# A change to a kernel

A Trainium2 kernel in Tile. Each change is traced through the code before it is run; then its result is given, and at the end why.

## The inputs

From the reference program:

~~~python
D_MODEL = 1024
BATCH = 1
SEQ = 256
DEPTH = 2
M_HEADS = 4
M_HEAD_DIM = 256
M_WIDTH = M_HEADS * M_HEAD_DIM
M_CHUNK = 128
CONV_WIDTH = 5
ATT_SLOTS = 8
ATT_HEAD_DIM = 64
ATT_PATTERNS = ((128, 1), (512, 4), (2048, 16))
N_PATTERNS = 3
ATT_HEADS = ATT_SLOTS * N_PATTERNS
ATT_WIDTH = ATT_HEADS * ATT_HEAD_DIM
ATT_OUT = ATT_SLOTS * ATT_HEAD_DIM
D_FF = -(-8 * D_MODEL // (3 * 256)) * 256
DN_ALPHA = (2 * DEPTH) ** 0.25
DN_BETA = (8 * DEPTH) ** -0.25
LN_EPS = 1e-5
NEG = -1e30
IN_SECTIONS = (2 * M_WIDTH, M_WIDTH, M_WIDTH, 4 * M_HEADS, 3 * ATT_WIDTH, 2 * D_MODEL)
N_IN = sum(IN_SECTIONS)
SSM_HEAD_DIM = 64
SSM_HEADS = D_MODEL // SSM_HEAD_DIM
SSM_WIDTH = SSM_HEADS * SSM_HEAD_DIM
SSM_GROUPS = 2
SSM_STATE = 128
SSM_CONV = 7
SSM_CHUNK = 128
ATTN_HEAD_DIM = 64
ATTN_HEADS = D_MODEL // ATTN_HEAD_DIM
ATTN_KV_HEADS = ATTN_HEADS // 4
ATTN_WIDTH = ATTN_HEADS * ATTN_HEAD_DIM
KV_WIDTH = ATTN_KV_HEADS * ATTN_HEAD_DIM
WINDOW = 128
ATTN_BLOCK = 128
def setup_inputs(seed=0):
    out = dict(first_inputs(seed))
    for name, value in second_inputs(seed + 1).items():
        if name != "x":
            out[name + "_2"] = value
    return out
def setup_inputs(seed=0):
    import zlib
    import numpy as np
    out = dict(_drawn_inputs(seed))
    spreads = {}
    factors = {'conv_w': 3.649,
     'conv_b': 64.0,
     'gn_w': 32.603,
     'b_ada': 3.549,
     'conv_b_2': 3.745,
     'attn_sink_2': 8.0,
     'ffn_conv_b_2': 8.0}
    for name, (base, spread) in spreads.items():
        noise = np.random.default_rng([zlib.crc32(name.encode()), seed]).standard_normal(out[name].shape)
        drawn = base * np.exp(spread * noise) if base else spread * noise
        out[name] = __import__('jax').numpy.asarray(drawn.astype(out[name].dtype))
    for name, factor in factors.items():
        out[name] = (out[name] * factor).astype(out[name].dtype)
    return out
~~~

## The kernel

This version passes the check below. Parts that the changes do not touch are left out, as marked.

~~~python
# ... lines 1 to 4 stand in the diff
from concourse import mybir
from concourse._compat import with_exitstack
F32 = mybir.dt.float32
F32R = mybir.dt.float32r
AF = mybir.ActivationFunctionType
ALU = mybir.AluOpType
AX = mybir.AxisListType
P = 128
T = 256
D = 1024
# ... lines 15 to 18 left out
LN_EPS = 1e-5
# ... lines 20 to 25 left out
C_ID, C_TU, C_TL, C_MK = 0, 128, 256, 384
# ... lines 27 to 34 left out
EARLY = [("m_o", 0, 0), ("m_v", 0, 0), ("m_o", 0, 1), ("m_v", 0, 1), ("a_v", 0, 0)]
def mixer1_chunks(l):
    out = []
    if l == 0:
        out += [d + (0,) for d in EARLY] + [d + (1,) for d in EARLY[:3]]
    for hp in range(2):
        if l == 0:
            out += [("m_v", l, 1, 1)] * hp
        else:
            out += [(nm, l, hp, kh) for nm in ("m_o", "m_v") for kh in range(2)]
        for h in (2 * hp, 2 * hp + 1):
            for kh, nm in enumerate(("m_q", "m_k")):
                out += [(nm, l, h)] + [("a_v", l, h, kh)] * (h < 3 and (l, h, kh) != (0, 0, 0))
# ... lines 48 to 52 left out
    out += [("w_o", l, hf, kh) for hf in range(2) for kh in range(2)]
    return out
def ffn1_chunks(l):
    out = [("w13p", l, kh) for kh in range(2)] + [("w13", l, f) for f in range(2, NF)]
    out += [("w2", l, c) for c in range(11)]
    return out
def mixer2_chunks(l):
    out = [("zp", l, kh) for kh in range(2)]
# ... lines 61 to 65 left out
def ffn2_chunks(l):
    out = [("upp", l, kh) for kh in range(2)] + [("up", l, f) for f in range(2, NF)]
# ... lines 68 to 71 left out
def spread(main, extra, first, last):
    out = list(main[:first])
    n, m, done = last - first, len(extra), 0
    for i in range(first, last):
        out.append(main[i])
        while done < m * (i + 1 - first) // n:
            out.append(extra[done])
            done += 1
    return out + list(main[last:])
def make_plan():
    first = [("ada", 0, SEC[n], q) for q in range(4) for n in ("sc1", "sh1")]
    plan = []
    for l in range(DEPTH):
        m1 = spread(mixer1_chunks(l), ada_chunks(l, ["g1", "sc2", "sh2"]), 20, 46)
        plan += m1 if l else (first[:2] + m1[:2] + first[2:4] + m1[2:3] + first[4:6] + m1[3:5] +
                                 first[6:] + m1[5:])
        nxt = ada_chunks(l + 1, ["sc1", "sh1"]) if l + 1 < DEPTH else []
        plan += spread(ffn1_chunks(l), ada_chunks(l, ["g2"]) + nxt, 2, 26)
    for l in range(DEPTH):
        plan += mixer2_chunks(l) + ffn2_chunks(l)
    return plan
APART = [("w13p", l, kh) for l in range(DEPTH) for kh in range(2)] + [("upp", l, 0) for l in range(DEPTH)]
# ... lines 94 to 100 left out
def host_arrays(inp):
    w = {k: np.ascontiguousarray(v) for k, v in inp.items()}
    plan = make_plan()
    ws = np.empty((len(plan), P, 2048), np.float32)
# ... lines 105 to 117 left out
    for i, d in enumerate(plan):
# ... lines 119 to 181 left out
        ws[i] = o
# ... lines 183 to 201 left out
    perm = np.concatenate([r(0, T, 2), r(1, T, 2)])
    bt = np.empty((8, P, 2, 512), np.float32)
    for tt in range(2):
        qi = perm[tt * P:(tt + 1) * P]
        for g, (win, dil) in enumerate(PATTERNS):
            kj = perm if g == 0 else qi
# ... lines 208 to 222 left out
    res = {
        "x": w["x"].reshape(2, P, D).transpose(1, 0, 2), "c": w["c"].reshape(8, P).T, "crow": w["c"].reshape(1, D), "ws": ws, "pv1": pv1, "pv2": pv2,
# ... lines 225 to 229 left out
def two_blocks_kernel(ctx: ExitStack, tc: tile.TileContext, a: dict, out: bass.AP, stop=None):
    nc = tc.nc
    V, S, G, PE = nc.vector, nc.scalar, nc.gpsimd, nc.tensor
    plan = make_plan()
    cp = ctx.enter_context(tc.tile_pool(name="const", bufs=1))
# ... lines 235 to 243 left out
    def tmp(shape, name, dt=F32, bufs=None, parts=P):
        tp, shared = cur["tp"], cur["shared"]
        size = 4 * int(np.prod(shape))
        if size > 256:
            size = next(z for z in shared if z >= size)
            return tp.tile([parts] + list(shape), dt, tag=f"s{size}", name=name, bufs=shared[size])
        return tp.tile([parts] + list(shape), dt, tag=f"t{size}", name=name, bufs={128: 4, 256: 9}.get(size, 8))
    def bank(name):
        return sm.tile([P, 512], F32, tag="sm", name=name)
    def lbank(name):
        return lin.tile([P, 512], F32, tag="lin", name=name)
    cst = cp.tile([P, N_CST], F32, name="cst")
    x = cp.tile([P, 2, D], F32, name="xres")
    for tt in range(2):
        nc.sync.dma_start(x[:, tt], a["x"][:, tt])
    crow = tmp([D], "crow")
    trow = tmp([D], "trow")
    c1 = tmp([D], "crow1", parts=1)
    S.dma_start(c1, a["crow"])
    S.dma_start(cst[:, :P], a["cst"][:, :P])
    ident = cst[:, C_ID:C_ID + P]
# ... lines 265 to 271 left out
    halves_ = tmp([P], "halves", parts=1)
    V.memset(halves_, 0.5)
# ... lines 274 to 277 left out
    for l in range(DEPTH):
        pv1.append(cp.tile([P, a["pv1"].shape[2]], F32, name=f"pv1_{l}"))
        pv2.append(cp.tile([P, a["pv2"].shape[2]], F32, name=f"pv2_{l}"))
        rw2.append(cp.tile([P, 80], F32, name=f"rw2_{l}"))
    S.dma_start(pv1[0], a["pv1"][0])
    def late_params():
        nc.sync.dma_start(cst[:, P:], a["cst"][:, P:])
        nc.sync.dma_start(cact, a["c"])
        tc0 = cp.tile([P, 8], F32, name="tc0")
        S.activation(tc0, cact, AF.Tanh, scale=0.5)
        V.scalar_tensor_tensor(tc0, tc0, 1.0, cact, ALU.add, ALU.mult)
        V.tensor_scalar(cact, tc0, 0.5, None, ALU.mult)
        nc.sync.dma_start(pv1[1], a["pv1"][1])
        for l in range(DEPTH):
            nc.sync.dma_start(pv2[l], a["pv2"][l])
            nc.sync.dma_start(rw2[l], a["rows2"][l:l + 1, :].to_broadcast([P, 80]))
    def rowbc(l, off, n, tag, bufs):
# ... lines 295 to 306 stand in the diff
    skew = dp.tile([P, 16 * 512], F32, tag="skew", name="skew", bufs=1)
    def rel_table():
        oh = tmp([512], "oh", parts=33)
        rb = tmp([16], "relb", parts=33)
        G.dma_start(oh, a["onehot"])
        G.dma_start(rb, a["relb"])
        ps = bank("rel")
        PE.matmul(ps[0:16, :], rb, oh, start=True, stop=True)
        rt = tmp([512], "rt", parts=16)
# ... lines 316 to 319 left out
    st = {"emitted": 0, "used": 0, "cap": len(plan)}
# ... lines 321 to 323 left out
    def ada_step(d, raw):
        _, l, sec, q = d
        if sec not in (2, 5):
            if q == 0:
                ada[l, sec] = tmp([8], f"adap{sec}", bufs=1)
            for i in range(2):
                ct = 2 * q + i
                src = raw[:, i * D:(i + 1) * D]
                V.tensor_tensor_reduce(src, src, crow, 1.0, pv1[l][:, 136 + sec * 8 + ct:137 + sec * 8 + ct], ALU.mult,
                                       ALU.add, ada[l, sec][:, ct:ct + 1])
# ... lines 334 to 337 left out
        for i in range(2):
            kt = 2 * q + i
            src = raw[:, i * D:(i + 1) * D]
            if kt == 0:
                V.tensor_scalar(acc, src, cact[:, 0:1], None, ALU.mult)
            else:
                V.scalar_tensor_tensor(acc, src, cact[:, kt:kt + 1], acc, ALU.mult, ALU.add)
        if q < 3:
            return
        gt = tmp([D], "grow", bufs=2)
        G.dma_start(gt, a["rows1"][l:l + 1, sec * D:(sec + 1) * D].to_broadcast([P, D]))
        ada[l, sec] = gt
        def spread_rows():
            for hf in range(2):
                ps = bank("adag")
                PE.matmul(ps, ones, acc[:, hf * 512:(hf + 1) * 512], start=True, stop=True)
# ... lines 354 to 360 stand in the diff
            if e[0] == 0:
# ... lines 362 to 368 stand in the diff
        halves = []
        apart = d in APART
        if apart:
            his, los = (big(nm, F32R, (P, 2, 1024)) for nm in ("hib", "lob"))
        for j in range(2):
            src = raw[:, j * 1024:(j + 1) * 1024]
            if apart:
                hi, lo = his[:, j], los[:, j]
# ... lines 377 to 384 stand in the diff
        while st["emitted"] < min(n, st["cap"]):
            emit_load(st["emitted"])
            st["emitted"] += 1
    def cap_at(d):
        st["cap"] = plan.index(d)
    deferred = []
    def defer(n, fn):
        deferred.append([n, fn])
    def tick():
        for e in deferred:
            e[0] -= 1
        while True:
            e = next((e for e in deferred if e[0] <= 0), None)
            if e is None:
# ... lines 399 to 404 left out
    def chunk(*d):
        i = st["used"]
        while plan[i][0] == "ada":
            i += 1
        assert plan[i] == d, (plan[i], d)
        st["used"] = i + 1
        ahead, j = 0, i + 1
        while ahead < LOOKAHEAD and j < len(plan):
            ahead += plan[j][0] != "ada"
            j += 1
        ensure(j)
        return ready.pop(i)
    def mm3(outp, sh, sl, mh, ml, first, last):
        PE.matmul(outp, sh, mh, start=first, stop=False)
        PE.matmul(outp, sh, ml, start=False, stop=False)
        PE.matmul(outp, sl, mh, start=False, stop=last)
    def half_views(half, n):
        return tuple(t_.rearrange("p (k n) -> p k n", n=n) for t_ in half)
    def lin_st(w, u, nk=8):
# ... lines 424 to 426 left out
        for half in w:
            hi, lo = half_views(half, 1024 // nk)
            for c in range(8 // nk):
                if o % 2 == 0:
                    banks.append(lbank("lst"))
                ob = banks[-1][:, (o % 2) * T:(o % 2) * T + T]
                o += 1
                for kt in range(nk):
                    mm3(ob, hi[:, kt, c * P:(c + 1) * P], lo[:, kt, c * P:(c + 1) * P], uh[:, kt, :], ul[:, kt, :],
                        kt == 0, kt == nk - 1)
        return banks
    def mv_part(k, half, tt, u, outs, perm=False, first=0, last=7):
        hi, lo = half_views(half, 512)
        for i in range(2):
            kt = k + i
            sl = []
            for t_ in u:
                v = t_[:, kt, :]
                sl.append(v.rearrange("p (i r) -> p r i", r=2)[:, tt, :] if perm else v[:, tt * P:(tt + 1) * P])
            PE.matmul(outs[tt], sl[0], hi[:, i, :], start=kt == first, stop=False)
            PE.matmul(outs[tt], sl[0], lo[:, i, :], start=False, stop=False)
            PE.matmul(outs[tt], sl[1], hi[:, i, :], start=False, stop=kt == last)
    def lin_mv(ws, u, outs, perm=False):
        run = lambda k, half, tt: mv_part(k, half, tt, u, outs, perm)
        parts = [(k0 + 2 * j, half) for k0, w in ws for j, half in enumerate(w)]
        if len(ws) > 1:
            for tt in range(2):
                for k, half in parts:
                    run(k, half, tt)
        else:
# ... lines 457 to 472 stand in the diff
            ev = tmp([512], "ltv")
            S.activation(ev, outs[tt], AF.Copy)
            for c in range(4):
                PE.transpose(res[c // 2][:, (c % 2) * T + tt * P:(c % 2) * T + (tt + 1) * P], ev[:, c * P:(c + 1) * P],
                             ident)
        return res
    def unit(us, half, tt, act, outs, first, last):
        hi, lo = half_views(half, 512)
        for i, (kt, hf) in enumerate(us):
# ... lines 482 to 485 left out
            PE.matmul(o, sh, lo[:, i, :], start=False, stop=False)
            PE.matmul(o, sl, hi[:, i, :], start=False, stop=kt == last)
    def lin_units(w, us, act, outs, first, last):
        for j, half in enumerate(w):
            for tt in range(2):
                unit(us[2 * j:2 * j + 2], half, tt, act, outs, first, last)
# ... lines 492 to 494 left out
    def pinned():
        traced = nc.cur_bb.bb.instructions
        n0 = len(traced)
        yield
        prev = {}
        for i in traced[n0:]:
            e = i.engine
            if e in engines:
                if e in prev:
                    tc.add_manual_dep(i, prev[e].name, mybir.DependencyInfo(
                        mybir.DependencyClass.NoSync, mybir.DependencyReason.DATA), reason="pinned")
                prev[e] = i
        pins.clear()
        pins.update(prev)
    def load_next():
        st["cap"] = st["emitted"] + 1
        ensure(st["cap"])
    def cross(tail, norm, first):
        ws, act, outs, k0, k1, res, hfs = tail
        parts = [(us[2 * j:2 * j + 2], half) for w, us in ws for j, half in enumerate(w)]
        ln, tr = norm
        u = new_u() if tr else None
        vouts = []
        def head(tt):
            vouts.append(lbank("ltt"))
            for i, half in enumerate(first_w):
                mv_part(2 * i, half, tt, u, vouts)
        with pinned():
            for us, half in parts:
                unit(us, half, 0, act, outs, k0, k1)
# ... lines 525 to 527 left out
            for us, half in parts[:4]:
                unit(us, half, 1, act, outs, k0, k1)
# ... lines 530 to 533 left out
            if tr:
                tr(0, u)
            for us, half in parts[4:]:
                unit(us, half, 1, act, outs, k0, k1)
            if first:
                load_next()
                first_w = [half for d in first for half in chunk(*d)]
            res(hfs[-1], 1)
            ln(1)
            if first:
                head(0)
                tr(1, u)
                head(1)
        st["cap"] = len(plan)
        if first:
            j, k = st["emitted"], 0
            while k < LOOKAHEAD:
                k += plan[j][0] != "ada"
                j += 1
            with tc.issue_after(pins[V.engine]), tc.issue_after(pins[S.engine]):
                ensure(j)
        return u, vouts
    def transpose_to(src, dst, scale, bias, tt):
        tk = slice(tt * P, (tt + 1) * P)
        for g in range(2):
            ps = bank("tr")
            uf = tmp([4, P], "uf")
            for i in range(4):
                ct = 4 * g + i
                PE.transpose(ps[:, i * P:(i + 1) * P], src[:, ct * P:(ct + 1) * P], ident)
            for i in range(4):
                ct = 4 * g + i
                sc, pc = scale[:, ct:ct + 1], ps[:, i * P:(i + 1) * P]
                if bias is None:
                    S.activation(uf[:, i, :], pc, AF.Copy, scale=sc)
                else:
                    S.activation(uf[:, i, :], pc, AF.Identity, scale=sc, bias=bias[:, ct:ct + 1])
            hi, lo = (t_[:, 4 * g:4 * g + 4, tk] for t_ in dst)
            S.activation(hi, uf, AF.Copy)
            V.tensor_tensor(lo, uf, hi.bitcast(F32), ALU.subtract)
# ... lines 574 to 577 left out
    def norm_stats(tt, hf, stats):
        V.bn_stats(stats[:, tt, hf, :], x[:, tt, hf * 512:(hf + 1) * 512])
    def layer_norm(stats, tt, gr=None, br=None):
        mv = tmp([2], "lnmv")
        rs = tmp([1], "lnrs")
        V.bn_aggr(mv, stats[:, tt, :, :].rearrange("p a b -> p (a b)"))
        V.tensor_scalar(rs, mv[:, 1:2], LN_EPS, None, ALU.add)
        powm(rs, rs, 1)
        if gr is None:
            return V.tensor_scalar(x[:, tt, :], x[:, tt, :], mv[:, 0:1], rs, ALU.subtract, ALU.mult)
        else:
            V.scalar_tensor_tensor(x[:, tt, :], x[:, tt, :], mv[:, 0:1], gr, ALU.subtract, ALU.mult)
            for c in (slice(0, 512), slice(512, D)):
                V.scalar_tensor_tensor(x[:, tt, c], x[:, tt, c], rs, br[:, c], ALU.mult, ALU.add)
    def affine(l, which):
        gr = rowbc(l, 6 * D + which * 2 * D, D, "gb", 1)
        for tt in range(2):
            G.tensor_tensor(out=x[:, tt, :], in0=x[:, tt, :], in1=gr, op=ALU.mult)
        br = rowbc(l, 6 * D + which * 2 * D + D, D, "gb", 1)
        for tt in range(2):
            G.tensor_tensor(out=x[:, tt, :], in0=x[:, tt, :], in1=br, op=ALU.add)
    def u_coef(l, half, gb):
        sh, sc = ada[l, 3 * half], ada[l, 3 * half + 1]
        s1 = tmp([8], "us1")
        V.tensor_scalar(s1, sc, 1.0, None, ALU.add)
        if gb is None:
            return s1, sh
        g_, b_ = gb
        b1 = tmp([8], "ub1")
        V.tensor_tensor(b1, b_, s1, ALU.mult)
        V.tensor_tensor(b1, b1, sh, ALU.add)
        s2 = tmp([8], "us2")
        V.tensor_tensor(s2, g_, s1, ALU.mult)
# ... lines 611 to 629 stand in the diff
            V.tensor_scalar(s1, sc[:, c], 1.0, None, ALU.add)
# ... lines 631 to 639 stand in the diff
        y2 = tmp([n], tag + "y2")
        p = tmp([n], tag + "p")
        V.scalar_tensor_tensor(e, xin, -1.0, xin, ALU.mult, ALU.max)
        S.activation(e, e, AF.Exp, scale=-1.0)
        V.tensor_scalar(y, e, 2.0, None, ALU.add)
        V.reciprocal(y, y)
        V.tensor_tensor(y, y, e, ALU.mult)
        V.tensor_tensor(y2, y, y, ALU.mult)
        V.tensor_scalar(p, y2, 2.0 / 17, None, ALU.mult)
# ... lines 649 to 652 left out
    def small_weights(src, n, tag):
        raw = tmp([8 * n], tag + "r", bufs=1)
        hi = tmp([8 * n], tag + "h", F32R, bufs=1)
        lo = tmp([8 * n], tag + "l", F32R, bufs=1)
        nc.sync.dma_start(raw, src)
        S.activation(hi, raw, AF.Copy)
        V.tensor_tensor(lo, raw, hi.bitcast(F32), ALU.subtract)
        return hi.rearrange("p (k n) -> p k n", k=8), lo.rearrange("p (k n) -> p k n", k=8)
    def small_lin(w, u, n):
        hi, lo = w
        zt = bank("smz")
        for kt in range(8):
            mm3(zt[0:n, :T], hi[:, kt, :], lo[:, kt, :], u[0][:, kt, :], u[1][:, kt, :], kt == 0, kt == 7)
        zs_ = tmp([T], "smzs", parts=n)
        V.tensor_copy(zs_, zt[0:n, :T])
        ps = bank("smt")
        for tt in range(2):
            PE.transpose(ps[:, tt * n:(tt + 1) * n], zs_[:, tt * P:(tt + 1) * P], ident[0:n, 0:n])
        return ps
    def conv_silu(ps, nt, cw, cb, ntap, ct0, dst):
        acc = tmp([nt, T], "cacc")
        xin = tmp([nt, T], "cin")
        S.activation(xin, ps.rearrange("p (c t) -> p c t", c=nt), AF.Copy)
        m = ntap // 2
        for c in range(nt):
            src = xin[:, c, :]
            k0 = (ct0 + c) * ntap
            S.activation(acc[:, c, :], src, AF.Identity, scale=cw[:, k0 + m:k0 + m + 1],
                         bias=cb[:, ct0 + c:ct0 + c + 1])
            for j in range(ntap):
                if j == m:
                    continue
                s = j - m
                lo, hi = max(0, -s), min(T, T - s)
                V.scalar_tensor_tensor(acc[:, c, lo:hi], src[:, lo + s:hi + s], cw[:, k0 + j:k0 + j + 1],
                                       acc[:, c, lo:hi], ALU.mult, ALU.add)
# ... lines 689 to 695 stand in the diff
        V.tensor_scalar(gnh, gnw, 0.5, None, ALU.mult)
        z = tmp([2, 16], "zgs")
        z4 = z.rearrange("p t n -> p (t n)").rearrange("p (e x h) -> p e x h", x=2, h=4)
        ls = tmp([16], "ls")
        def gates_a():
            wgt = small_weights(a["wg"][l], 16, "wg")
            bg = rowbc(l, 10 * D, 16, "bg", 1)
            zp = small_lin(wgt, u, 16)
            V.tensor_tensor(z, zp[:, 0:32].rearrange("p (t n) -> p t n", t=2),
# ... lines 705 to 709 left out
            V.scalar_tensor_tensor(ls, ff, 0.0, lp, ALU.min, ALU.subtract)
# ... lines 711 to 715 left out
        def gates_b():
            cu = bank("cum")
# ... lines 718 to 723 left out
            V.tensor_tensor(gg.rearrange("p (e h) -> p e h", h=4), z4[:, :, 0, :],
                            bcum.rearrange("p (e h) -> p e h", h=4), ALU.subtract)
        def gates_c():
            tr = bank("gtr")
            for tt in range(2):
                PE.transpose(tr[0:8, tt * P:(tt + 1) * P], gg[:, tt * 8:tt * 8 + 8], ident)
            gr = tmp([T], "gr8", parts=8)
            V.tensor_copy(gr, tr[0:8, :T])
# ... lines 732 to 738 left out
        def att_values(g, kh):
            if kh == 0 and (l or g):
                avb[:] = [lbank("avl"), lbank("avl")]
            vb = avb
            v = vt[:, g] if g < 2 else vt2
            if l == 0 and g == 0:
                if kh:
                    lin_half(1, chunk("a_v", l, g, 1), u, v, perm=True)
                    va.append(v)
                tick()
                return
            lin_mv([(4 * kh, chunk("a_v", l, g, kh))], u, vb, perm=True)
            tick()
            if kh == 0:
                return
            for tt in range(2):
                S.activation(v[:, tt, :], vb[tt], AF.Copy)
            va.append(v)
# ... lines 757 to 759 left out
        def head(h, qT, kT, v):
            hc = (h % 2) * 256
            s = {}
            def scores():
                sp = bank("ms")
# ... lines 765 to 772 left out
                for d in range(2):
                    for tt in range(2):
                        if d == 0:
                            lo, hi, m0 = (0, 128, 128) if tt == 0 else (0, 256, 0)
                        else:
                            lo, hi, m0 = (0, 256, 256) if tt == 0 else (128, 256, 256)
                        rngs.append((d, tt, lo, hi, m0, 2 * tt + d))
                for d, tt, lo, hi, m0, e in rngs:
                    V.tensor_tensor_reduce(E[:, d, tt, lo:hi], grow[:, d * 4 + h, lo:hi], mk[:, m0:m0 + hi - lo],
                                           -1.0, -2 * NEG, ALU.add, ALU.min, gn[:, e:e + 1])
                for d, tt, lo, hi, m0, e in rngs:
                    S.activation(E[:, d, tt, lo:hi], E[:, d, tt, lo:hi], AF.Exp, scale=-1.0, bias=gn[:, e:e + 1])
                for d, tt, lo, hi, m0, e in rngs:
                    V.tensor_tensor_reduce(E[:, d, tt, lo:hi], E[:, d, tt, lo:hi], sp[:, tt * T + lo:tt * T + hi],
                                           1.0 / 64, 0.0, ALU.mult, ALU.add, den[:, e:e + 1])
                fl = tmp([4], "fl")
                V.tensor_tensor(fl, gn, b4[:, :, h], ALU.subtract)
# ... lines 790 to 800 left out
            def trans():
                tr = bank("mpt")
                for tt in range(2):
                    for c in range(2):
                        PE.transpose(tr[:, c * T + tt * P:c * T + (tt + 1) * P], s["p"][:, tt, c * P:(c + 1) * P],
                                     ident)
                pt = tmp([2, T], "mPT")
                S.activation(pt, tr.rearrange("p (c t) -> p c t", c=2), AF.Copy)
                s["pt"] = pt
            def pv_():
                o = bank("mo")
# ... lines 812 to 816 left out
                mv = tmp([2, 2], "hmv")
                rs = tmp([2], "hrs")
                for tt in range(2):
                    V.bn_stats(stt[:, tt, :], o[:, tt * T:(tt + 1) * T])
                    V.bn_aggr(mv[:, tt, :], stt[:, tt, :])
                V.tensor_scalar(rs, mv[:, :, 1], LN_EPS, None, ALU.add)
                powm(rs, rs, 2)
                hg = tmp([2, T], "hg")
                for tt in range(2):
                    V.tensor_scalar(hg[:, tt, :], o[:, tt * T:(tt + 1) * T], mv[:, tt, 0:1], rs[:, tt:tt + 1],
                                    ALU.subtract, ALU.mult)
                V.scalar_tensor_tensor(hg, oth[:, :, h * 256:(h + 1) * 256], 1.0, hg, ALU.add, ALU.mult)
                s["hg"] = hg
            def fin():
                tr = bank("mht")
                for c in range(2):
                    for tt in range(2):
                        PE.transpose(tr[:, c * T + tt * P:c * T + (tt + 1) * P], s["hg"][:, tt, c * P:(c + 1) * P],
                                     ident)
                for c in range(2):
                    ct = 2 * h + c
                    S.activation(ya[0][:, ct, :], tr[:, c * T:(c + 1) * T], AF.Copy, scale=gnh[:, ct:ct + 1])
                    V.scalar_tensor_tensor(ya[1][:, ct, :], tr[:, c * T:(c + 1) * T], gnh[:, ct:ct + 1],
                                           ya[0][:, ct, :].bitcast(F32), ALU.mult, ALU.subtract)
            for i, fn in enumerate((scores, trans, pv_, fin)):
                defer(1 + i, fn)
        for hp in range(2):
            def o_tail(hp, ob):
                for tt in range(2):
                    S.activation(oth[:, tt, hp * 512:(hp + 1) * 512], ob[tt], AF.Tanh, scale=0.5)
# ... lines 847 to 862 stand in the diff
                        if i != 1:
                            o_tail(i // 2, [dst[i][:, tt, :] for tt in range(2)])
                    gates_a()
                else:
                    tick()
                    tick()
                    lin_half(1, chunk("m_v", 0, 1, 1), u, vs[1])
                    tick()
                v = vs[hp]
            else:
                ob = ob0
                if hp:
                    ob = [lbank("mol"), lbank("mol")]
                    lin_mv([(4 * kh, chunk("m_o", l, hp, kh)) for kh in range(2)], u, ob)
# ... lines 877 to 882 left out
                vb = [lbank("mvl"), lbank("mvl")]
                for kh in range(2):
                    lin_mv([(4 * kh, chunk("m_v", l, hp, kh))], u, vb)
                    tick()
                v = tmp([2, 512], "mv")
                for tt in range(2):
                    S.activation(v[:, tt, :], vb[tt], AF.Copy)
            for h in (2 * hp, 2 * hp + 1):
                qk = []
                for i, nm in enumerate(("m_q", "m_k")):
                    ps, = lin_st(chunk(nm, l, h), u)
                    t_ = tmp([2, T], nm, bufs=2)
                    conv_silu(ps, 2, conv_w, conv_b, 5, 8 * i + 2 * h, t_)
                    qk.append(t_)
# ... lines 897 to 902 left out
        def slots(j, qk):
# ... lines 904 to 907 left out
            def score(i):
                def run():
                    h0 = 64 * i
                    for tt in range(2):
# ... lines 912 to 914 left out
                        sp = bank("as")
# ... lines 916 to 927 left out
            def trans():
                V.reciprocal(r, sums)
                for i in range(2):
                    for b in range(2):
                        tr = bank("apt")
                        for k in range(2):
                            for tt in range(2):
                                PE.transpose(tr[:, k * T + tt * P:k * T + (tt + 1) * P],
                                             s[i, tt][:, (2 * b + k) * P:(2 * b + k + 1) * P], ident)
                        pt = tmp([2, T], "aPT", bufs=4)
                        src = tr.rearrange("p (k t) -> p k t", k=2)
                        if b:
                            S.activation(pt, src, AF.Copy)
                        else:
                            V.tensor_copy(pt, src)
                        s["t", i, b] = pt
            def pv_():
                o = bank("ao")
# ... lines 946 to 951 left out
                for tt in range(2):
                    for i in range(2):
                        e = 2 * tt + i
                        PE.matmul(o[64 * i:64 * i + 64, T + tt * P:T + (tt + 1) * P],
                                  r[:, e:e + 1].to_broadcast([P, 64]), ident, start=True, stop=True)
                rb = tmp([T], "arb")
                S.activation(rb, o[:, T:], AF.Copy)
                os_ = tmp([T], "aos")
                V.tensor_tensor(os_, o[:, :T], rb, ALU.mult)
                src = os_.rearrange("p (r i) -> p r i", r=2)
                dh = yb[0][:, j, :].rearrange("p (i r) -> p r i", r=2)
                dl = yb[1][:, j, :].rearrange("p (i r) -> p r i", r=2)
                S.activation(dh, src, AF.Copy)
                V.tensor_tensor(dl, src, dh.bitcast(F32), ALU.subtract)
            for n_, fn in ((1, score(0)), (2, score(1)), (3, trans), (4, pv_)):
                defer(n_, fn)
        for j in range(4):
            qk = [tmp([2, T], "aqk") for _ in range(3)]
            for g in range(3):
                ps, = lin_st(chunk("a_qk", l, j, g), u)
                src = ps.rearrange("p (c i r) -> p c r i", c=2, r=2)
                dst = qk[g].rearrange("p c (r i) -> p c r i", r=2)
                S.activation(dst[:, 0], src[:, 0], AF.Copy, scale=0.125)
                V.tensor_copy(dst[:, 1], src[:, 1])
# ... lines 976 to 978 left out
        for c in range(8):
            if c % 4 == 0:
                gab.append(big("gab", shape=(P, 4, 2, T)))
            ps, = lin_st(chunk("gab", l, c), u)
            S.activation(gab[c // 4][:, c % 4].rearrange("p x t -> p (x t)"), ps, AF.Tanh, scale=0.5)
            tick()
        flush()
        for c in range(2):
            for i, ps in enumerate(lin_st(chunk("w_b", l, c), yb, nk=4)):
# ... lines 988 to 990 left out
        for c in range(4):
            ps, = lin_st(chunk("w_a", l, c), ya)
# ... lines 993 to 997 left out
            S.activation(mh, ga, AF.Copy)
            V.tensor_tensor(ml, ga, mh.bitcast(F32), ALU.subtract)
        stats = tmp([2, 2, 6], "lnst")
        gr = ada[l, 2]
        yo = {(hf, tt): lbank("wo") for hf in range(2) for tt in range(2)}
        act = lambda kt: tuple(t_[:, kt, :] for t_ in m)
        cs = [(hf, kh) for hf in range(2) for kh in range(2)]
        part = lambda hf, kh: (chunk("w_o", l, hf, kh), [(4 * kh + i, hf) for i in range(4)])
        lin_units(*part(*cs[0]), act, yo, 0, 7)
        cap_at(("w13p", l, 0))
        ws = [part(*c) for c in cs[1:]]
        return stats, (ws, act, yo, 0, 7, lambda hf, tt: residual(yo[hf, tt], hf, tt, gr, stats), (0, 1))
    def residual(yo, hf, tt, gr, stats):
        c = slice(hf * 512, (hf + 1) * 512)
# ... lines 1012 to 1014 left out
        norm_stats(tt, hf, stats)
    def ff_tiles():
        hs = [big("ffh", F32R) for _ in range(3)]
        ls_ = [big("ffl", F32R) for _ in range(3)]
        return lambda kt: (hs[kt // 8][:, kt % 8, :], ls_[kt // 8][:, kt % 8, :])
    def ffn_in(kind, l, u, outs, tail, mid=None):
        for f, ps in enumerate(turned(outs)):
            tail(f, ps)
        for f in range(2, NF):
            tail(f, lin_st(chunk(kind, l, f), u)[0])
            if mid and f == 10:
                mid()
    def ffn_out(kind, l, act, res, nxt):
        outs = {(hf, tt): lbank("ffo") for hf in range(2) for tt in range(2)}
        for c in range(8):
            lin_units(chunk(kind, l, c), w2_units(c), act, outs, 0, NF - 1)
# ... lines 1031 to 1036 left out
        ws = [(chunk(kind, l, c), w2_units(c)) for c in (8, 9, 10)]
        return ws, act, outs, 0, NF - 1, lambda hf, tt: res(outs[hf, tt], hf, tt), (1,)
    def ffn1(l, u, outs):
        act = ff_tiles()
        def tail(f, ps):
            th = tmp([T], "fth")
            S.activation(th, ps[:, :T], AF.Tanh, scale=0.5)
            V.scalar_tensor_tensor(th, th, 1.0, ps[:, :T], ALU.add, ALU.mult)
            gt = tmp([T], "fgt")
            V.tensor_tensor(gt, th, ps[:, T:], ALU.mult)
            fh, fl = act(f)
            S.activation(fh, gt, AF.Copy)
            V.tensor_tensor(fl, gt, fh.bitcast(F32), ALU.subtract)
        ffn_in("w13", l, u, outs, tail, rel_table if l == DEPTH - 1 else None)
# ... lines 1051 to 1066 stand in the diff
            stats, tail = mixer1(l, u, outs)
        u, outs = cross(tail, ln_norm(stats, u_coef(l, 1, (pv[:, 104:112], pv[:, 112:120]))),
                        [("w13p", l, kh) for kh in range(2)])
        affine(l, 0)
        stats, tail = ffn1(l, u, outs)
        gb = (pv[:, 120:128], pv[:, 128:136])
    def rms_sum(tt, hf, ss):
        j = tmp([512], "rsq")
        S.activation(j, x[:, tt, hf * 512:(hf + 1) * 512], AF.Square, accum_out=ss[:, tt, hf:hf + 1])
    def rms_rstd(ss, tt):
        rs = tmp([1], "rrs")
        V.tensor_tensor(rs, ss[:, tt, 0:1], ss[:, tt, 1:2], ALU.add)
        V.tensor_scalar(rs, rs, 1.0 / D, RMS_EPS, ALU.mult, ALU.add)
        powm(rs, rs, 1)
        return rs
    def rms_norm(ss, w, before=None):
        xn = {}
        def ln(tt):
            if before:
                before(tt)
            rs = rms_rstd(ss, tt)
            xn[tt] = tmp([D], "xn")
            V.tensor_scalar(xn[tt], x[:, tt, :], rs, None, ALU.mult)
# ... lines 1090 to 1093 left out
    def last_ln(tt):
        layer_norm(stats, tt, gr, br)
        for hf in range(2):
            rms_sum(tt, hf, ss)
    zp = lambda l: [("zp", l, kh) for kh in range(2)]
    u, outs = cross(tail, rms_norm(ss, pv2[0][:, 0:8], last_ln), zp(0))
# ... lines 1100 to 1102 left out
    def mixer2(l, u, zouts):
# ... lines 1104 to 1130 left out
        def acum():
            cu = bank("acu")
# ... lines 1133 to 1140 left out
        def arows():
            tr = bank("atr")
            for tt in range(2):
                PE.transpose(tr[0:32, tt * P:(tt + 1) * P], ac[:, tt, :], ident)
            ar = tmp([T], "ar32", parts=32)
            V.tensor_copy(ar, tr[0:32, :T])
# ... lines 1147 to 1153 left out
        def cb_prep(g):
            def run():
                ps = bank("cb")
# ... lines 1157 to 1160 left out
                def masked(dst, src, tri):
                    V.scalar_tensor_tensor(dst, src, 0.25, tri, ALU.mult, ALU.mult)
                for d, tri in ((0, triU), (1, triL)):
                    masked(t_[:, d, 0:128], ps[:, 0:128], tri)
                    S.activation(t_[:, d, 128:256], ps[:, 128 * (d + 1):128 * (d + 2)], AF.Copy, scale=0.25)
# ... lines 1166 to 1168 left out
        def xs_trans(i, xt):
            def run():
                tr = bank("xst")
                for tt in range(2):
                    for c in range(2):
                        PE.transpose(tr[:, tt * T + c * P:tt * T + (c + 1) * P], xt[:, c, tt * P:(tt + 1) * P], ident)
                xq = tmp([2, 256], "xq")
                S.activation(xq, tr.rearrange("p (t c) -> p t c", t=2), AF.Copy, scale=0.5)
# ... lines 1177 to 1188 left out
        def ssd_quarter(i, xt):
            s = {}
            def mats(h):
                def run():
# ... lines 1193 to 1201 left out
                    for d in range(2):
                        col = slice(16 * d + h, 16 * d + h + 1)
# ... lines 1204 to 1212 left out
            def prod(pr):
                def run():
                    if pr == 0:
                        s["y"] = bank("sy")
# ... lines 1217 to 1223 left out
                    ct = 2 * i + pr
                    V.scalar_tensor_tensor(ysb[:, ct, :], xt[:, pr, :], dsk[:, ct:ct + 1], o, ALU.mult, ALU.add)
# ... lines 1226 to 1228 left out
        def group_norm(g):
            def run():
                ss = bank("gss")
                js = []
                for c in (4 * g, 4 * g + 2):
# ... lines 1234 to 1237 left out
                    js.append(j)
# ... lines 1239 to 1244 left out
                powm(rt, rt, 2)
                rs = bank("grs")[:, :T]
                for tt in range(2):
                    PE.matmul(rs[:, tt * P:(tt + 1) * P], rt[:, tt:tt + 1].to_broadcast([P, P]), ident, start=True,
                              stop=True)
                for c in (4 * g, 4 * g + 2):
                    for k in range(2):
                        V.scalar_tensor_tensor(ysb[:, c + k, :], ysb[:, c + k, :], snh[:, c + k:c + k + 1], rs,
                                               ALU.mult, ALU.mult)
                    hi, lo = (t_[:, c:c + 2, :] for t_ in mixs)
                    S.activation(hi, ysb[:, c:c + 2, :], AF.Copy)
                    V.tensor_tensor(lo, ysb[:, c:c + 2, :], hi.bitcast(F32), ALU.subtract)
# ... lines 1257 to 1260 left out
        def attn(c):
            s = {}
            wts = {}
            def load(i):
                def run():
                    wts[i] = tmp([2, 384], "wtab")
                    src = bass.AP(tensor=skew.tensor, offset=skew.offset + (4 * c + 2 * i) * 512 + 127,
                                  ap=[[16 * 512 - 1, P], [512, 2], [1, 384]])
                    nc.sync.dma_start(wts[i], src)
# ... lines 1270 to 1274 left out
            def score(i):
                def run():
# ... lines 1277 to 1279 left out
                    sp = bank("qs")
# ... lines 1281 to 1293 left out
            def trans(i):
                def run():
                    tr = bank("qtr")
                    for tt in range(2):
                        for k in range(2):
                            PE.transpose(tr[:, k * T + tt * P:k * T + (tt + 1) * P], s[i][:, tt, k * P:(k + 1) * P],
                                         ident)
                    pt = tmp([2, T], "qPT", bufs=4)
                    if i % 2:
                        S.activation(pt, tr.rearrange("p (k t) -> p k t", k=2), AF.Copy)
                    else:
                        V.tensor_copy(pt, tr.rearrange("p (k t) -> p k t", k=2))
                    s["t", i] = pt
                return run
            def pv_():
# ... lines 1309 to 1315 left out
                rp = bank("qrt")
                for e in range(8):
                    pr, i, tt = e // 4, e % 2, (e // 2) % 2
                    c0 = 4 * pr + 2 * i + tt
                    PE.matmul(rp[64 * i:64 * i + 64, pr * T + tt * P:pr * T + (tt + 1) * P],
                              r[:, c0:c0 + 1].to_broadcast([P, 64]), ident, start=True, stop=True)
                rb = tmp([2, T], "qrb")
                S.activation(rb, rp.rearrange("p (i t) -> p i t", i=2), AF.Copy)
                s["rb"] = rb
            def pv2_():
                o = bank("qo")
# ... lines 1327 to 1333 left out
            def fin():
                on = tmp([2, T], "qon")
                V.tensor_tensor(on, s["o"].rearrange("p (i t) -> p i t", i=2), s["rb"], ALU.mult)
                hi, lo = (t_[:, 2 * c:2 * c + 2, :] for t_ in mixa)
                S.activation(hi, on, AF.Copy)
                V.tensor_tensor(lo, on, hi.bitcast(F32), ALU.subtract)
# ... lines 1340 to 1349 left out
        def q_tail(c, ps):
            qt = tmp([2, T], "q2t")
            S.activation(qt, ps.rearrange("p (c t) -> p c t", c=2), AF.Copy, scale=0.125)
# ... lines 1353 to 1355 left out
        def pump(n, m=0):
            for _ in range(n):
                if queue:
                    queue.pop(0)()
            for _ in range(m):
                if aqueue:
                    aqueue.pop(0)()
        def do_z(c, ps):
            t_ = tmp([2, T], "zth")
            S.activation(t_, ps.rearrange("p (c t) -> p c t", c=2), AF.Tanh, scale=0.5)
            V.scalar_tensor_tensor(zs[:, 2 * c:2 * c + 2, :], t_, 1.0, ps.rearrange("p (c t) -> p c t", c=2), ALU.add, ALU.mult)
        def st(kind, *d):
            return lin_st(chunk(kind, l, *d), u)[0]
        for c, ps in enumerate(turned(zouts)):
# ... lines 1370 to 1375 left out
        ps = st("x", 0)
# ... lines 1377 to 1379 left out
        ps = st("k2")
# ... lines 1381 to 1386 left out
        for tt in range(2):
            o = vb[:, tt * 256:(tt + 1) * 256]
            for j, half in enumerate(w):
                hi, lo = half_views(half, 256)
# ... lines 1391 to 1410 left out
        outs = {(hf, tt): lbank("wo2") for hf in range(2) for tt in range(2)}
# ... lines 1412 to 1425 left out
    def ffn2(l, u, outs):
# ... lines 1427 to 1429 left out
        def tail(f, ps):
# ... lines 1431 to 1451 left out
    for l in range(DEPTH):
        if l:
            u, outs = cross(tail, rms_norm(ss, pv2[l][:, 0:8]), zp(l))
        ss, tail = mixer2(l, u, outs)
        u, outs = cross(tail, rms_norm(ss, pv2[l][:, 8:16]), [("upp", l, kh) for kh in range(2)])
        ss, tail = ffn2(l, u, outs)
    fw = tmp([D], "gb", bufs=1)
    G.dma_start(fw, a["fnw"].to_broadcast([P, D]))
    def finish(tt):
        rs = rms_rstd(ss, tt)
        for hf in range(2):
# ... lines 1463 to 1481 left out
~~~

## The check

Each version is built for the chip and then run in the instruction-level simulator with its race detector on. The run must end, and the outputs must be finite and agree with the reference within bounds. A version can fail by a data race, a semaphore race, a deadlock, NaN or inf, wrong values, a read of memory that it has not written, or a refusal by the build. The simulator fills memory that was never written with NaN and refuses most reads of bytes that still belong to an earlier tile. Tile gives a tile its slot at its first write; tiles of one tag take their slots in the order in which the code first writes them, while other ready work may be reordered; a deadlock over slots is found when the kernel is built. The race detector takes semaphore waits and drains, with what follows from them, as order. Queue order serves between TensorE's matmuls and transposes, except in the row-tile case below; on another engine it does not order a compute instruction's write after an earlier compute instruction's read, whatever the distance. It also counts as data races, when nothing orders them, two engines on one PSUM bank and 32-partition quadrant, reads included; two matmuls from different row tiles of one tiling mode into one bank and quadrant; and two Pool instructions in which different Q7 cores both read or both write the same 16 partitions, the cores being counted from each operand's start partition. A wait on an engine's compute instruction covers its earlier compute instructions. Most reads of SBUF or PSUM bytes last written under another tensor's name are refused, padding included.

## Change 1, to the kernel above

~~~diff
--- before.py
+++ after.py
@@ -1,4 +1,5 @@
 from contextlib import ExitStack, contextmanager
+from functools import partial
 import numpy as np
 import concourse.bass as bass
 import concourse.tile as tile
@@ -295,12 +296,6 @@
         t_ = tmp([n], tag)
         G.dma_start(t_, a["rows1"][l:l + 1, off:off + n].to_broadcast([P, n]))
         return t_
-    for hf in range(2):
-        h = slice(hf * 512, (hf + 1) * 512)
-        ps = bank("cbc")
-        PE.matmul(ps, halves_, c1[:, h], start=True, stop=True)
-        S.activation(trow[:, h], ps, AF.Tanh)
-        V.scalar_tensor_tensor(crow[:, h], trow[:, h], 1.0, ps, ALU.add, ALU.mult)
     def powm(dst, src, n):
         G.tensor_tensor(out=dst, in0=src, in1=mhalf[:, :n], op=ALU.pow)
     scrt = dp.tile([16, 512], F32, tag="scrt", name="scrt", bufs=1)
@@ -354,7 +349,7 @@
                 V.tensor_tensor(gt[:, hf * 512:(hf + 1) * 512], ps, gt[:, hf * 512:(hf + 1) * 512], ALU.add)
         ada_wait.append([4, spread_rows])
     ada_wait = []
-    def emit_load(i):
+    def emit_load(i, hold=None):
         d = plan[i]
         for e in list(ada_wait):
             e[0] -= 1
@@ -362,7 +357,12 @@
                 ada_wait.remove(e)
                 e[1]()
         raw = wp.tile([P, 2048], F32, tag="raw", name="raw", bufs=3)
-        nc.sync.dma_start(raw, a["ws"][i])
+        if i < 3:
+            for j in range(2):
+                h = slice(1024 * j, 1024 * j + 1024)
+                nc.sync.dma_start(raw[:, h], a["ws"][i][:, h])
+        else:
+            nc.sync.dma_start(raw, a["ws"][i])
         if d[0] == "ada":
             ada_step(d, raw)
             return
@@ -377,8 +377,13 @@
             else:
                 hi = wp.tile([P, 1024], F32R, tag="hi", name="hi", bufs=6)
                 lo = wp.tile([P, 1024], F32R, tag="lo", name="lo", bufs=6)
-            S.activation(hi, src, AF.Copy)
-            V.tensor_tensor(lo, src, hi.bitcast(F32), ALU.subtract)
+            steps = [partial(S.activation, hi, src, AF.Copy),
+                     partial(V.tensor_tensor, lo, src, hi.bitcast(F32), ALU.subtract)]
+            if hold is None:
+                for fn in steps:
+                    fn()
+            else:
+                hold += steps
             halves.append((hi, lo))
         ready[i] = halves
     def ensure(n):
@@ -457,16 +462,17 @@
             for k, half in parts:
                 for tt in range(2):
                     run(k, half, tt)
-    def lin_half(kh, w, u, dst, perm=False):
-        outs = [lbank("mvh") for _ in range(2)]
+    def half_tail(kh, w, u, dst, outs, j0=0, perm=False):
         for j, half in enumerate(w):
             for tt in range(2):
-                mv_part(4 * kh + 2 * j, half, tt, u, outs, perm, 4 * kh, 4 * kh + 3)
+                mv_part(4 * kh + 2 * (j + j0), half, tt, u, outs, perm, 4 * kh, 4 * kh + 3)
         for tt in range(2):
             if kh:
                 V.tensor_tensor(dst[:, tt, :], dst[:, tt, :], outs[tt], ALU.add)
             else:
                 S.activation(dst[:, tt, :], outs[tt], AF.Copy)
+    def lin_half(kh, w, u, dst, perm=False):
+        half_tail(kh, w, u, dst, [lbank("mvh") for _ in range(2)], perm=perm)
     def turned(outs):
         res = [lbank("lst") for _ in range(2)]
         for tt in range(2):
@@ -611,19 +617,36 @@
         return s2, b1
     def ln_norm(stats, coef):
         return (lambda tt: layer_norm(stats, tt)), (lambda tt, u: transpose_to(x[:, tt, :], u, *coef, tt))
-    def norm_u0(stats):
+    def norm_u0():
         u = new_u()
-        trs = []
+        stats = tmp([2, 2, 6], "lnst")
+        trs = [bank("tr") for _ in range(4)]
+        sil = []
+        mvs = []
         for tt in range(2):
-            layer_norm(stats, tt)
-        for g in range(4):
-            ps = bank("tr")
-            for k in range(2):
-                for tt in range(2):
-                    ct = 2 * g + k
-                    PE.transpose(ps[:, k * T + tt * P:k * T + (tt + 1) * P], x[:, tt, ct * P:(ct + 1) * P], ident)
-            trs.append(ps)
-        def step(g):
+            for hf in range(2):
+                norm_stats(tt, hf, stats)
+            mv = tmp([2], "lnmv")
+            rs = tmp([1], "lnrs")
+            V.bn_aggr(mv, stats[:, tt, :, :].rearrange("p a b -> p (a b)"))
+            V.tensor_scalar(rs, mv[:, 1:2], LN_EPS, None, ALU.add)
+            powm(rs, rs, 1)
+            mvs.append((mv, rs))
+        for hf in range(2):
+            h = slice(hf * 512, (hf + 1) * 512)
+            ps = lbank("cbc")
+            PE.matmul(ps, halves_, c1[:, h], start=True, stop=True)
+            S.activation(trow[:, h], ps, AF.Tanh)
+            sil.append((h, ps))
+        for tt in range(2):
+            mv, rs = mvs[tt]
+            V.tensor_scalar(x[:, tt, :], x[:, tt, :], mv[:, 0:1], rs, ALU.subtract, ALU.mult)
+            h, ps = sil[tt]
+            V.scalar_tensor_tensor(crow[:, h], trow[:, h], 1.0, ps, ALU.add, ALU.mult)
+            for ct in range(8):
+                PE.transpose(trs[ct // 2][:, (ct % 2) * T + tt * P:(ct % 2) * T + (tt + 1) * P],
+                             x[:, tt, ct * P:(ct + 1) * P], ident)
+        def step(g, between=None):
             sh, sc = ada[0, 0], ada[0, 1]
             c = slice(2 * g, 2 * g + 2)
             s1 = tmp([2], "us1")
@@ -631,9 +654,26 @@
             uf = tmp([2, T], "uf")
             V.tensor_scalar(uf[:, 0], trs[g][:, :T], s1[:, 0:1], sh[:, 2 * g:2 * g + 1], ALU.mult, ALU.add)
             S.activation(uf[:, 1], trs[g][:, T:], AF.Identity, scale=s1[:, 1:2], bias=sh[:, 2 * g + 1:2 * g + 2])
+            if between:
+                between()
             S.activation(u[0][:, c, :], uf, AF.Copy)
             V.tensor_tensor(u[1][:, c, :], uf, u[0][:, c, :].bitcast(F32), ALU.subtract)
-        return u, step
+        st["cap"] = 4
+        ensure(2)
+        hold = []
+        emit_load(2, hold)
+        st["emitted"] = 3
+        hold[0]()
+        step(0, hold[1])
+        hold[2]()
+        hold[3]()
+        ws = [chunk(*d, 0) for d in EARLY[:2]]
+        outs = [[lbank("mvh") for _ in range(2)] for _ in range(2)]
+        for w, o in zip(ws, outs):
+            for tt in range(2):
+                mv_part(0, w[0], tt, u, o, False, 0, 3)
+        st["cap"] = len(plan)
+        return u, (step, ws, outs)
     def log1p_exp_neg(xin, n, tag):
         e = tmp([n], tag + "e")
         y = tmp([n], tag + "y")
@@ -689,7 +729,7 @@
         th = tmp([nt, T], "cth")
         S.activation(th, acc, AF.Tanh, scale=0.5)
         V.scalar_tensor_tensor(dst, th, 1.0, acc, ALU.add, ALU.mult)
-    def mixer1(l, u, ob0=None, step=None):
+    def mixer1(l, u, ob0=None, begun=None):
         pv = pv1[l]
         conv_w, conv_b, gnw = pv[:, 0:80], pv[:, 80:96], pv[:, 96:104]
         gnh = tmp([8], "gnh")
@@ -847,16 +887,18 @@
             if l == 0:
                 if hp == 0:
                     vs = [tmp([2, 512], "mv") for _ in range(2)]
+                    step, ws, obs = begun
                     dst = [oth[:, :, :512], vs[0], oth[:, :, 512:], vs[1], vt[:, 0]]
-                    ensure(2)
-                    step(0)
                     ensure(6)
                     step(1)
                     for i, d in enumerate(EARLY):
                         if i in (2, 4):
-                            ensure(3 * i + 1)
+                            ensure(2 * i + 5)
                             step(1 + i // 2)
-                        lin_half(0, chunk(*d, 0), u, dst[i], perm=i == 4)
+                        if i < 2:
+                            half_tail(0, ws[i][1:], u, dst[i], obs[i], 1)
+                        else:
+                            lin_half(0, chunk(*d, 0), u, dst[i], perm=i == 4)
                     late_params()
                     for i in range(3):
                         lin_half(1, chunk(*EARLY[i], 1), u, dst[i])
@@ -1051,16 +1093,13 @@
         stats = tmp([2, 2, 6], "lnst")
         return stats, ffn_out("w2", l, act, lambda yo, hf, tt: residual(yo, hf, tt, ada[l, 5], stats),
                               ("m_o", l + 1, 0, 0) if l + 1 < DEPTH else ("zp", 0, 0))
-    stats = tmp([2, 2, 6], "lnst")
-    for tt in range(2):
-        for hf in range(2):
-            norm_stats(tt, hf, stats)
     gb = None
     for l in range(DEPTH):
         pv = pv1[l]
         if l == 0:
-            u, step = norm_u0(stats)
-            stats, tail = mixer1(l, u, step=step)
+            with pinned():
+                u, begun = norm_u0()
+            stats, tail = mixer1(l, u, begun=begun)
         else:
             u, outs = cross(tail, ln_norm(stats, u_coef(l, 0, gb)), [("m_o", l, 0, kh) for kh in range(2)])
             affine(l - 1, 1)
~~~

### Trace

1. Hunks in order.
- `partial` is imported.
- The `cbc` loop that made `trow` and `crow` goes; it used two `sm` banks.
- `emit_load` takes `hold`. For `i < 3`, `raw` is loaded by two DMAs. The hi/lo split is either called or appended to `hold`.
- `lin_half` is split into `half_tail(kh, w, u, dst, outs, j0, perm)` plus a wrapper.
- `norm_u0` now holds the statistics, the `cbc` matmuls (in `lin`), the normalisation, the 16 transposes, the first loads, `step(0)` and the first quarter of two linears.
- `mixer1` takes `begun` and has changed `ensure` counts. The top-level statistics go, and `norm_u0` is wrapped in `pinned()`.

2. Plan indices. `make_plan` is unchanged: 0,1 are ada q0 (sc1, sh1). 2 is `("m_o",0,0,0)` and 3 is `("m_v",0,0,0)`. 4,5 are ada q1 and 6 is `("m_o",0,1,0)`. 7,8 are ada q2, 9 is `("m_v",0,1,0)`, 10 is `("a_v",0,0,0)`, and 11,12 are ada q3.
`ada_step` fills columns `2q, 2q+1`, so `step(g)` needs q = g.

3. Does every `step` find its coefficients written?
- `step(0)` follows `ensure(2)`, which emits 0 and 1.
- `step(1)` follows `ensure(6)`: 4 and 5 are in.
- At i = 2, `ensure(2 * i + 5)` is 9 and covers 7, 8 before `step(2)`. At i = 4 it is 13 and covers 11, 12 before `step(3)`.

The old `3*i+1` gave 7 at i = 2 and leaned on the lookahead of earlier `chunk` calls. Those calls have moved and are capped, and the new 9 makes up for that exactly.

4. Counters through `norm_u0`. `cap` is 4 and `ensure(2)` brings `emitted` to 2. `emit_load(2, hold)` puts four partials in `hold` (hi0, lo0, hi1, lo1), sets `ready[2]`, and `emitted` becomes 3.
All four are called: `hold[0]()`, `hold[1]` as `between`, then `hold[2]()` and `hold[3]()`, before any matmul is traced. The first `chunk` starts at used = 0, skips the ada entries to i = 2, passes its assert, sets used = 3, and `ensure(j)` is held to `min(j, 4)`, so 3 is emitted. The second takes i = 3 from `ready` and used is 4. Nothing is emitted twice or missed. `cap` then returns to `len(plan)`; at i = 2 in `mixer1`, `chunk` goes from 4 past ada to 6, which matches `EARLY[2]`.

5. Is the delayed call bound to the right tiles? `partial` binds `hi`, `src` and `lo` at creation, so the j = 1 pass does not rebind the j = 0 operands. The hi write is traced before the lo that reads `hi.bitcast(F32)`, so the dependency is recorded in the right direction.

6. The linears by hand. `mv_part(0, w[0], tt, u, o, False, 0, 3)` uses kt 0 and 1, with `start` at kt 0 and no `stop`. It reads `u[:, 0:2]`, written by `step(0)` as `c = slice(0, 2)`.
Later `half_tail(0, ws[i][1:], u, dst[i], obs[i], 1)` has j = 0, j0 = 1, so k = 2: kt 2 and 3 with `stop` at 3, after `step(1)`. The sum of kt 0..3 is what `lin_half(0, …)` gave. For i ≥ 2 the wrapper passes `perm=perm` by keyword and j0 stays 0, so halves are k = 0, 2. For kh = 1 they are 4, 6 with first 4, last 7.

7. Accumulation left open. Four `mvh` groups are open at once, each a [P, 512] tile and so a bank of its own. The Trainium skill's PSUM page says a starting matmul clears bits only in its own bank and quadrants, so no group clears another's. No other TensorE write goes to those banks before the second half.

8. Bank slots. `trs` holds four `sm` banks, as the old `norm_u0` did through `append`; nothing else in `sm` is first written before `step(3)` in the printed lines, since `cbc` moved to `lbank`.
In `lin`, two `cbc` are written and then read by the tanh and by the `crow` operation, both traced before the first `mvh` write. Then four `mvh` live together. `outs` in `mixer2` also keeps four `lin` banks live, so four exist. At i = 2 the next two `mvh` need a slot whose readers, the i = 0 evacuation, come earlier in the code. No cycle.

9. Transposes. Column offset `(ct % 2) * T + tt * P` in bank `ct // 2`: ct 0 gives 0 and 128; ct 1 gives 256 and 384; ct 7 lies in bank 3. That equals the old `k * T + tt * P` with ct = 2g + k. All sixteen are written before `step(0)`, each from an `x[:, tt]` already normalised. Clearing bits between them leaves data intact, and transposes do not accumulate here.

10. `crow` and its tag. First reader is `ada_step` for entry 0, in `ensure(2)`. Before it, `h, ps = sil[tt]` runs for both tt, so columns 0..511 and 512..1023 are both written. `ps` is half of c and `trow` is its tanh, as before. First writes in the shared tag remain c1, trow, crow. The `mv` tiles in `mixer1` come later, as before.

11. Weight slots. `raw` has three: 0, 1, 2, then 3 waits for entry 0, whose last reader is its reduction, traced earlier. `hi` and `lo` have six each; entries 2 and 3 take four, entry 6 makes six. With i = 2 reached, both halves of 2 and 3 have been read, so later loads wait only on earlier readers. `LOOKAHEAD` is in a left-out line; its reach from entry 6 is the old reach.

12. Split DMA. `h` is 0..1023 and 1024..2047, the same on both sides, so the whole of `raw` is written before `src` slices are read. Nothing overlaps.

13. Can `pinned()` make a cycle? It links each instruction on an engine in `engines` to the previous one on its engine in trace order. Data, bank and slot edges found above also run from earlier to later code, so every edge points forward. The edges carry no semaphore but replace none. `pins` is overwritten by the `pinned()` in `cross` before `pins[V.engine]` is read.

14. Engine pairs on a bank. In `step`, VectorE reads `trs[g][:, :T]` and ScalarE reads `[:, T:]` of the same bank; for `cbc`, ScalarE reads before VectorE through `trow`. Tile orders same-bank pairs, so these are waited for. `powm` on Pool touches SBUF only; `mv`, `rs` and the statistics use tags with eight slots, with two to three live.

15. Forecast. No fault was found. The riskiest new access is the first-quarter matmul in `norm_u0`, reading entry 2's held hi/lo and `u[:, 0:2]`; `hold[0]()` with `step(0, hold[1])` ahead of `chunk` closes it, and `ensure(2 * i + 5)` closes the later coefficients. The remaining doubt is the left-out pool sizes and `engines`. The version is expected to pass.

Verdict before the run: it passes the check (chance of passing: 90 in 100).

### Result

The version passed the check.

## Why change 1 passed

A near version read memory that it had not written, or went out of bounds:

~~~text
RuntimeError: Attempt to read data for sbuf tensor adap1_150 (id: 29) accessed memory that's uninitialized
~~~

From that version to this one:

~~~diff
--- before.py
+++ after.py
@@ -894,5 +894,5 @@
                     for i, d in enumerate(EARLY):
                         if i in (2, 4):
-                            ensure(3 * i + 1)
+                            ensure(2 * i + 5)
                             step(1 + i // 2)
                         if i < 2:
~~~

The easiest place to break is `step(2)`. It reads `sc[:, c]` with `c = slice(2 * g, 2 * g + 2)`, columns 4 and 5, which `ada_step` writes only from the q = 2 entry of sc1, plan index 7; the same columns of `sh` come from index 8 (sh1).

The change moves the first two `chunk` calls into `norm_u0`, under `st["cap"] = 4`, so their lookahead emits nothing past entry 3. `ensure(6)` then brings in entries 4 and 5 for `step(1)`. At i = 2 no further `chunk` call has run, so the explicit `ensure` alone must reach entry 8. `ensure(2 * i + 5)` is `ensure(9)`, which emits 6, 7 and 8. At i = 4 both formulas give 13.

The near version's `ensure(3 * i + 1)` is `ensure(7)` and stops at entry 6. Its message names `adap1_150`, the scale tile for section 1. The read is likely `V.tensor_scalar(s1, sc[:, c], 1.0, None, ALU.add)` in `step(2)`.

The same `3 * i + 1` stood in the passing kernel. There the uncapped `chunk` calls for i = 0 and 1 had already loaded ahead; with `LOOKAHEAD` (a left-out line) of 2 or more, entries 7 and 8 were in. The deciding rule is the check's: memory never written may not be read by a VectorE instruction such as this `V.tensor_scalar`. In straight code, Tile's own dependencies order a read only after a write that the code has already traced.

The trace in hindsight. The forecast was right. Step 3 decided it: it counted 7 against 9 at i = 2 and named the moved, capped `chunk` calls. Step 4 is false in "before any matmul is traced": the two `cbc` matmuls are traced earlier, and the four calls precede only the `mvh` matmuls. Step 14 is false in "with two to three live" for the statistics: `lnst` takes 96 bytes, and one such tile is live. Neither touches the outcome. Steps 8 and 11 rested on left-out pool sizes and `LOOKAHEAD`, and step 13 on the left-out `engines`. The pass settles these for the build and simulator: slots suffice and no cycle arises. Chip behaviour is not run.

To carry over. When calls that load ahead as a side effect are moved or capped, recount for each later reader which plan entries have been emitted, and check that the explicit `ensure` alone reaches the one that writes its columns.
